# A change to a kernel

A Trainium2 kernel in raw Bass. Each change is traced through the code before it is run; then its result is given, and at the end why.

## The inputs

From the reference program:

~~~python
D_MODEL = 1024
BATCH = 1
SEQ = 512
DEPTH = 1
N_Q_HEADS = 8
N_KV_HEADS = 2
HEAD_DIM = 64
ATTN_WIDTH = N_Q_HEADS * HEAD_DIM
WINDOW = 128
BLOCK = 128
CONV_WIDTH = D_MODEL - ATTN_WIDTH
CONV_K = 3
QKV_COLS = (N_Q_HEADS + 2 * N_KV_HEADS) * HEAD_DIM
IN_COLS = QKV_COLS + 3 * CONV_WIDTH
N_EXPERTS = 32
TOP_K = 4
D_FF = D_MODEL
SWIGLU_ALPHA = 1.702
SWIGLU_LIMIT = 7.0
MOE_BLOCK = 128
EPS = 1e-5
kernel_name = "hymba_conv_swa_sink_alibi_moe"
_drawn_inputs = setup_inputs
def setup_inputs(seed: int = 0) -> dict:
    key = jax.random.key(seed)
    ks = jax.random.split(key, 16)
    f32 = jnp.float32
    nrm = lambda k, shape, scale: jax.random.normal(k, shape, f32) * scale
    return {
        'x': nrm(ks[0], (BATCH, SEQ, D_MODEL), 1.0),
        'g_mix': 1.0 + nrm(ks[1], (DEPTH, D_MODEL), 0.02),
        'w_in': nrm(ks[2], (DEPTH, D_MODEL, IN_COLS), D_MODEL ** -0.5),
        'conv_w': nrm(ks[3], (DEPTH, CONV_K, CONV_WIDTH), CONV_K ** -0.5),
        'sinks': nrm(ks[4], (DEPTH, N_Q_HEADS), 0.5),
        'g_attn_out': 1.0 + nrm(ks[5], (DEPTH, ATTN_WIDTH), 0.02),
        'g_conv_out': 1.0 + nrm(ks[6], (DEPTH, CONV_WIDTH), 0.02),
        'w_out': nrm(ks[7], (DEPTH, D_MODEL, D_MODEL), D_MODEL ** -0.5),
        'g_ffn': 1.0 + nrm(ks[8], (DEPTH, D_MODEL), 0.02),
        'w_router': nrm(ks[9], (DEPTH, D_MODEL, N_EXPERTS), D_MODEL ** -0.5),
        'b_router': nrm(ks[10], (DEPTH, N_EXPERTS), 0.01),
        'w1': nrm(ks[11], (DEPTH, N_EXPERTS, D_MODEL, 2 * D_FF), D_MODEL ** -0.5),
        'b1': nrm(ks[12], (DEPTH, N_EXPERTS, 2 * D_FF), 0.02),
        'w2': nrm(ks[13], (DEPTH, N_EXPERTS, D_FF, D_MODEL), D_FF ** -0.5),
        'b2': nrm(ks[14], (DEPTH, N_EXPERTS, D_MODEL), 0.02),
        'g_final': 1.0 + nrm(ks[15], (D_MODEL,), 0.02),
    }
def setup_inputs(seed=0):
    import zlib
    import numpy as np
    out = dict(_drawn_inputs(seed))
    spreads = {}
    factors = {'b1': 6.77, 'b2': 7.859, 'g_final': 2.865}
    for name, (base, spread) in spreads.items():
        noise = np.random.default_rng([zlib.crc32(name.encode()), seed]).standard_normal(out[name].shape)
        drawn = base * np.exp(spread * noise) if base else spread * noise
        out[name] = __import__('jax').numpy.asarray(drawn.astype(out[name].dtype))
    for name, factor in factors.items():
        out[name] = (out[name] * factor).astype(out[name].dtype)
    return out
~~~

## The kernel

This version passes the check below. Parts that the changes do not touch are left out, as marked.

~~~python
from contextlib import ExitStack
import concourse.bass as bass
from concourse import mybir
F32 = mybir.dt.float32
F32R = mybir.dt.float32r
BF16 = mybir.dt.bfloat16
I32 = mybir.dt.int32
U32 = mybir.dt.uint32
ALU = mybir.AluOpType
ACT = mybir.ActivationFunctionType
AX_X = mybir.AxisListType.X
P = 128
D = 1024
SEQ = 512
TB = SEQ // P
KT = D // P
HEADS, KV_HEADS, HD = 8, 2, 64
GRP = HEADS // KV_HEADS
AW = HEADS * HD
CW = D - AW
CT = CW // P
CONV_K = 3
QKV = (HEADS + 2 * KV_HEADS) * HD
CONV_COLS = 3 * CW
QKV_TILES = QKV // P
E = 32
TOPK = 4
FF = 1024
SLOT = 2 * FF
W2_SLOTS = 4
# ... lines 31 to 39 left out
ROWS = SEQ * TOPK
LIST_BLOCKS = SEQ // P
MAX_OVERFLOW = ROWS // (P + 1)
OVF_ROWS = 16
KINDS = "BBSS" + "BBS" * 9 + "S"
BIG = [kind == "B" for kind in KINDS]
N_BIG = sum(BIG)
HALF = P // 2
LIST_COLS = LIST_BLOCKS * E
# ... lines 49 to 56 left out
def layer_kernel(nc, x, g_mix, w_in, conv_w, sinks, g_attn_out, g_conv_out, w_out,
                 g_ffn, w_router, b_router, w1, b1, w2, b2, g_final, out):
    ctx = ExitStack()
    with ctx:
        def sb(name, shape, dt=F32):
            return ctx.enter_context(nc.sbuf_tensor(name, shape, dt))
        def sb_r(name, shape, offset, dt=F32R):
# ... lines 64 to 70 stand in the diff
        X = sb("X", [P, TB, D])
        xnT_lo = sb_r("xnT_lo", [P, TB, KT, P], nc.sbuf_base - TB * D * 4)
        gain_a = sb("gain_a", [P, D])
# ... lines 74 to 86 left out
        normed = sb("normed", [P, 2, D])
# ... lines 88 to 100 left out
        bias_split = sb("bias_split", [3 * E, 2 * FF + D], BF16)
# ... lines 102 to 133 left out
        tok_value = sb("tok_value", [P, TB, 2], BF16)
        tok_static = sb("tok_static", [P, 2], I32)
        where = sb("where", [P, 2 * E])
        row_f = sb("row_f", [P, TB, TOPK])
        first_row = sb("first_row", [P, TB])
        smaller = sb("smaller", [P, TB, TOPK, TOPK])
# ... lines 140 to 148 stand in the diff
        place_rank = sb("place_rank", [E, E])
# ... lines 150 to 155 left out
        ovf_m = sb("ovf_m", [E, 3, E])
# ... lines 157 to 159 left out
        ps = ctx.enter_context(nc.psum_tensor("ps", [P, 8, 512], F32))
        w_conv_sb = ring1[:, 0:KT * CONV_COLS].rearrange("p (k c) -> p k c", k=KT)
        w_lo_qkv = ring2_r[:, 0:KT * QKV].rearrange("p (k c) -> p k c", k=KT)
        w_lo_conv = ring1_r[:, 0:KT * CONV_COLS].rearrange("p (k c) -> p k c", k=KT)
        def weight_tile(m):
            if m < QKV_TILES:
                c0 = (AW, 0, P, 2 * P, 3 * P, AW + P)[m]
                raw, low, at = w_qkv_sb, w_lo_qkv, KT * QKV + (m % 2) * KT * P
            else:
                n, part = (m - QKV_TILES) // 3, (m - QKV_TILES) % 3
                c0 = (1, 2, 0)[part] * CW + n * P
                raw, low, at = w_conv_sb, w_lo_conv, ((n % 2) * 3 + part) * KT * P
# ... lines 172 to 174 left out
        bias_raw = ring1[0:3 * E, spare + HEADS * 2 * P:spare + HEADS * 2 * P + 2 * FF]
# ... lines 176 to 190 left out
        attn_sq, attn_sqs, conv_y = (early[:, n * SEQ:(n + 1) * SEQ] for n in range(3))
# ... lines 192 to 197 stand in the diff
        gated_y = normed
# ... lines 199 to 207 left out
        x_in = [sem(f"x_in{t}") for t in range(TB)]
# ... lines 209 to 221 stand in the diff
        negmax_ready, exp_done = sem("negmax_ready"), sem("exp_done")
# ... lines 223 to 226 left out
        pv_done, osq_ready, o_ready, osqs_ready, csqs_ready = sem("pv_done"), sem("osq_ready"), sem("o_ready"), sem("osqs_ready"), sem("csqs_ready")
# ... lines 228 to 234 stand in the diff
        pick_ready, tok_summed, sort_ready, order_done, order_ready = sem("pick_ready"), sem("tok_summed"), sem("sort_ready"), sem("order_done"), sem("order_ready")
        counts_done, nb_ready, prefix_done, ovf_ready, ovf_in = sem("counts_done"), sem("nb_ready"), sem("prefix_done"), sem("ovf_ready"), sem("ovf_in")
        ovf_stored = sem("ovf_stored")
        list_filled, list_written, slots_in, tok_ready = sem("list_filled"), sem("list_written"), sem("slots_in"), sem("tok_ready")
        slots_ready, sel_ready = sem("slots_ready"), sem("sel_ready")
        cur_copied, cur_ready = sem("cur_copied"), sem("cur_ready")
        rows_in, rows_cleared = sem("rows_in"), sem("rows_cleared")
# ... lines 242 to 249 left out
        rows_ovf, y_ovf = sem("rows_ovf"), sem("y_ovf")
# ... lines 251 to 298 left out
        def _(sp):
            with nc.allow_non_contiguous_dma(reason="small parameter columns"):
                for t in range(TB):
                    sp.dma_start(X[:, t, :], x[0, t * P:(t + 1) * P, :]).then_inc(x_in[t], 16)
                    if t == 0:
                        sp.dma_start(gain_a[:, :], g_mix[0].partition_broadcast(P)).then_inc(gains_in, 16)
# ... lines 305 to 331 stand in the diff
                sp.dma_start(w_out_sb[:, k, :], w_out_v[:, k, :]).then_inc(wout_early, 16)
            for part, k in enumerate(W_OUT_LATE):
# ... lines 334 to 340 stand in the diff
                src = w2[0, e].rearrange("(s k p) n -> p s k n", p=P, k=W2_K)
                sp.dma_start(ring[:, r, :].rearrange("p (k n) -> p k n", k=W2_K), src[:, k, :, :]).then_inc(slot_in[r], 16)
            def load(i, _parity):
# ... lines 344 to 347 left out
                for k in range(KT):
# ... lines 349 to 354 left out
                    elif i == 1 and k < W2_SLOTS:
                        if k == 0:
                            sp.wait_ge(rows_in, 16)
# ... lines 358 to 404 left out
        def _(pe):
# ... lines 406 to 433 left out
            def scores_of(n, odd):
# ... lines 435 to 443 left out
                for h in range(odd, HEADS, 2):
                    g, half, at = h // GRP, (h % 2) * HD, head_place(h)
# ... lines 446 to 613 left out
            def w1_big(parity, slot, piece):
                for c in range(4):
                    mm(ps[:, c, :], bias_sel[:, parity, :], bias_split[:, c * 512:(c + 1) * 512], start=True, stop=False)
                for k in range(KT):
# ... lines 618 to 620 left out
                    for c in range(4):
                        cols = slice(c * 512, (c + 1) * 512)
# ... lines 623 to 626 left out
            def w1_small(i, parity):
# ... lines 628 to 631 left out
                for k in range(KT):
                    _, r, loads = w1_slot(i, k)
                    pe.wait_ge(slot_in[r], loads * 16)
                    rows = blockT_raw[:, k % 4, k // 4 * HALF:(k // 4 + 1) * HALF]
# ... lines 636 to 641 left out
            def turn_act(i):
                pe.wait_ge(actv_ready, i + 1)
                if i == E - 1:
                    act_turned_read(i - 1)
                else:
                    rows_read(i + 1)
                turn(BIG[i], act_v, act_turned)
            def w2_big(parity, slot, piece, bank):
# ... lines 650 to 653 left out
                for s in range(W2_SLOTS):
# ... lines 655 to 657 left out
                    for k in range(W2_K):
                        a_hi, a_lo = actT_hi[:, s * W2_K + k, :], actT_lo[:, s * W2_K + k, :]
                        last = s == W2_SLOTS - 1 and k == W2_K - 1
                        for n in range(2):
                            cols = slice(k * D + n * 512, k * D + (n + 1) * 512)
# ... lines 663 to 691 left out
            def second_product(i, parity, bank):
                act_turned_read(i)
                if BIG[i]:
                    w2_big(parity, lambda k: w2_slot(i, k), lambda k: piece_no["w2", i, k], bank)
                else:
# ... lines 697 to 702 stand in the diff
                    if i >= 2:
                        pe.wait_ge(y_ready, i - 1)
# ... lines 705 to 711 stand in the diff
            pe.wait_ge(lin_ready, E)
            second_product(E - 1, 1, B_GLU)
            def overflow(o, i):
                pe.wait_ge(rows_ovf, (o + 1) * 16)
                pe.wait_ge(y_ready, i)
                pe.wait_ge(actT_lo_ready, (o + N_BIG) * 2)
                turn_rows(gathered, B_T).then_inc(rows_turned, 1)
# ... lines 719 to 727 left out
        def _(dve):
            v = nc.vector
            chain = [0]
            def then(ins):
                chain[0] += 1
                ins.then_inc(dve_step, 1)
                dve.wait_ge(dve_step, chain[0])
# ... lines 735 to 738 left out
            def low_tile(m):
                dve.wait_ge(tile_hi, m + 1)
                raw, low, high = weight_tile(m)
                v.tensor_tensor(low, raw, high.bitcast(F32), ALU.subtract).then_inc(tile_lo, 1)
            def low_xn(t):
                for b in range(2):
                    dve.wait_ge(xn_hi, 2 * t + b + 1)
                    half = slice(4 * b, 4 * b + 4)
                    v.tensor_tensor(xnT_lo[:, t, half, :], ps[:, 2 * (t % 2) + b, :].rearrange("p (k t) -> p k t", k=4),
                                    xnT_hi[:, half, t * P:(t + 1) * P].bitcast(F32), ALU.subtract).then_inc(xn_lo, 1)
# ... lines 749 to 751 left out
            for t in range(TB):
# ... lines 753 to 755 left out
                norm(X[:, t, :], normed[:, t % 2, :], gain_a[:, :], X_STD + t, X_R + t, xn_ready)
# ... lines 757 to 762 stand in the diff
            v.tensor_copy(kT[0:HD, 0, :], ps[0:HD, 4, :]).then_inc(k_ready, 1)
            v.tensor_copy(kT[HD:P, 1, :], ps[HD:P, 4, :]).then_inc(k_ready, 1)
# ... lines 765 to 775 stand in the diff
                low_tile(QKV_TILES + part)
            def attended(n):
                dve.wait_ge(osq_ready, n + 1)
                v.tensor_tensor(attnT[:, :, n * P:(n + 1) * P], ps[:, 6 + n % 2, :].rearrange("p (c t) -> p c t", c=CT),
                                g_attn[:, :].unsqueeze(2).to_broadcast([P, CT, P]), ALU.mult).then_inc(o_ready, 1)
                v.tensor_reduce(attn_sqs[:, n * P:(n + 1) * P], attn_sq[:, :].rearrange("p (c t) -> p t c", c=CT), AX_X, ALU.add).then_inc(osqs_ready, 1)
            def biased_scores(n, odd):
                s0 = 0 if n else P
                at = slice(odd * HEADS // 2, (odd + 1) * HEADS // 2)
# ... lines 785 to 789 left out
                dve.sem_inc(scores_read, 1)
# ... lines 791 to 794 left out
            def low_mix(t):
                dve.wait_ge(mix_hi, t + 1)
                rows = slice(t * P, (t + 1) * P)
# ... lines 798 to 801 left out
            for n in range(TB):
# ... lines 803 to 841 left out
                for c in (1, 3):
# ... lines 843 to 847 left out
                    if c == 1:
                        v.tensor_scalar(convT[:, n, :], conv_y[:, :], g_conv[:, n:n + 1], None, ALU.mult).then_inc(convT_ready, 1)
# ... lines 850 to 857 left out
            v.tensor_reduce(conv_sqs[:, :], conv_sq.rearrange("p c t -> p t c"), AX_X, ALU.add).then_inc(csqs_ready, 1)
            low_mix(1)
            dve.wait_ge(gstd_ready, 1)
            then(v.reciprocal(r_group[:, :, :].rearrange("p g t -> p (g t)"), stat[:, A_STD:A_STD + 2 * TB]))
# ... lines 862 to 868 stand in the diff
                                       in1=xt, op0=ALU.mult, op1=ALU.add).then_inc(x2_half, 1)
            def second_norm(t):
                dve.wait_ge(std2_ready, t + 1)
# ... lines 872 to 877 stand in the diff
                v.tensor_copy(xnT[:, 4:8, t * P:(t + 1) * P],
                              ps[:, 5, :].rearrange("p (k t) -> p k t", k=4)).then_inc(h2T_b, 1)
            def select(t):
# ... lines 881 to 884 left out
                v.tensor_scalar(rt_small[:, b, 0:1], top8[:, b, 0:1], -1.0, None, ALU.mult).then_inc(negtop_ready, 1)
# ... lines 886 to 889 left out
                with nc.allow_low_precision(reason="sums of zeros and ones, at most 4"):
                    then(v.tensor_reduce(chosen[:, t, :], onehot[:, t, :, :].rearrange("p k e -> p e k"), AX_X, ALU.add))
                    v.tensor_tensor(chosen_cum[:, t + 1, :], chosen_cum[:, t, :], chosen[:, t, :], ALU.add).then_inc(chosen_ready, 1)
# ... lines 893 to 923 left out
            select(TB - 1)
# ... lines 925 to 931 stand in the diff
            then(v.scalar_tensor_tensor(out=ovf_m[:, 0, :], in0=ps[0:E, 4, E:2 * E], scalar=float(E), in1=key_bonus[:, :], op0=ALU.mult, op1=ALU.add))
            then(v.scalar_tensor_tensor(out=col[KEY], in0=ps[0:E, 4, 0:1], scalar=float(E), in1=own_bonus[:, :], op0=ALU.mult, op1=ALU.add))
            then(v.tensor_scalar(ovf_m[:, 1, :], ovf_m[:, 0, :], col[KEY], None, ALU.is_gt))
# ... lines 935 to 941 left out
            dve.sem_inc(sort_ready, 1)
# ... lines 943 to 945 left out
            for n in range(2, LIST_BLOCKS):
                then(v.tensor_scalar(col[MORE], col[COUNT], float(n * P), None, ALU.is_gt))
                then(v.tensor_tensor(col[BLOCKS], col[BLOCKS], col[MORE], ALU.add))
            v.tensor_copy(ovf_nb16[:, :], col[BLOCKS].to_broadcast([E, OVF_ROWS])).then_inc(nb_ready, 1)
            dve.wait_ge(order_done, 1)
# ... lines 951 to 957 stand in the diff
                                            op0=ALU.mult, op1=ALU.add))
                then(v.tensor_tensor(picked[:, :, :, :], onehot[:, :, :, :], ranks[:, :, :].unsqueeze(2).to_broadcast([P, TB, TOPK, E]), ALU.mult))
                then(v.tensor_reduce(row_f[:, :, :], picked[:, :, :, :], AX_X, ALU.add))
# ... lines 961 to 963 left out
                then(v.tensor_reduce(row_f[:, :, :], picked[:, :, :, :], AX_X, ALU.add))
                then(v.tensor_tensor(smaller[:, :, :, :], row_f[:, :, :].unsqueeze(3).to_broadcast([P, TB, TOPK, TOPK]),
                                     row_f[:, :, :].unsqueeze(2).to_broadcast([P, TB, TOPK, TOPK]), ALU.is_gt))
# ... lines 967 to 985 stand in the diff
                then(v.tensor_tensor(m[:, 1, :], m[:, 1, :], m[:, 2, :], ALU.mult))
                then(v.tensor_reduce(f[:, 1:2], m[:, 1, :], AX_X, ALU.add))
# ... lines 988 to 997 left out
                v.tensor_copy(ovf_tab[:, :], f[:, 0:OVF_W]).then_inc(ovf_ready, 1)
            def low_rows(i):
                for b in range(2):
                    dve.wait_ge(rows_hi, i * 2 + b + 1)
                    half = slice(4 * b, 4 * b + 4)
                    v.tensor_tensor(blockT_lo[:, half, :], ps_t[b], blockT_hi[:, half, :].bitcast(F32), ALU.subtract).then_inc(rows_lo, 1)
            def low_act(i):
                for b in range(2):
                    dve.wait_ge(actT_hi_ready, i * 2 + b + 1)
                    half = slice(4 * b, 4 * b + 4)
                    v.tensor_tensor(actT_lo[:, half, :], ps_t[b], actT_hi[:, half, :].bitcast(F32), ALU.subtract).then_inc(actT_lo_ready, 1)
# ... lines 1009 to 1015 left out
            def low_w2(i, ks):
                if BIG[i]:
                    for k in ks:
                        low_piece(w2_slot(i, k)[1], piece_no["w2", i, k], k % HI)
# ... lines 1020 to 1023 left out
            def product(i, big):
                dve.wait_ge(glu_ready, i + 1)
                dve.wait_ge(lin_ready, i + 1)
                v.scalar_tensor_tensor(out=width(lin_c, big), in0=width(lin_c, big), scalar=1.0, in1=width(glu_c, big),
                                       op0=ALU.add, op1=ALU.mult).then_inc(prod_ready, 1)
            def activated(i, big):
                dve.wait_ge(prod_ready, i + 1)
                dve.wait_ge(sig_ready, i + 1)
                if not (isinstance(i, int) and i == 0):
                    dve.wait_ge(act_turned, i)
                v.tensor_tensor(width(act_v, big), width(lin_c, big), width(sig, big), ALU.mult).then_inc(actv_ready, 1)
            def elementwise(i, _parity):
                if i and BIG[i - 1]:
                    low_act(i - 1)
                low_w1(i, range(HI - 1, KT))
                if i:
                    low_w2(i - 1, range(W2_SLOTS - 1))
                clamped(i, BIG[i], 2 * (w1_slot(i, KT - 1)[0] + 1))
                if i < E - 1 and BIG[i + 1]:
                    low_rows(i + 1)
                product(i, BIG[i])
                if i:
                    low_w2(i - 1, range(W2_SLOTS - 1, W2_SLOTS))
                activated(i, BIG[i])
                if i < E - 1:
# ... lines 1049 to 1057 stand in the diff
            list_entries()
# ... lines 1059 to 1066 left out
            def add_row(k, t):
# ... lines 1068 to 1070 left out
                v.tensor_tensor(X[:, t, :], X[:, t, :], y_rows[:, k, t, :], ALU.add).then_inc(sum_ready, 1)
# ... lines 1072 to 1099 left out
        def _(act):
            a = nc.scalar
            chain = [0]
            def then(ins):
                chain[0] += 1
                ins.then_inc(act_step, 1)
                act.wait_ge(act_step, chain[0])
# ... lines 1107 to 1111 left out
            def high_tile(m):
# ... lines 1113 to 1116 left out
                elif m == QKV_TILES:
                    act.wait_ge(conv_in, 16 * KT)
# ... lines 1119 to 1121 left out
                raw, _, high = weight_tile(m)
                a.activation(high, raw, ACT.Copy).then_inc(tile_hi, 1)
            def high_xn(t):
                act.wait_ge(xn_turned, t + 1)
                for b in range(2):
                    a.activation(xnT_hi[:, 4 * b:4 * b + 4, t * P:(t + 1) * P], ps[:, 2 * (t % 2) + b, :].rearrange("p (k t) -> p k t", k=4),
                                 ACT.Copy).then_inc(xn_hi, 1)
# ... lines 1129 to 1131 left out
            for t in range(TB):
                act.wait_ge(x_in[t], 16)
                row_std(X[:, t, :], waste, D, X_SUM + t, X_STD + t, std_ready)
# ... lines 1135 to 1150 stand in the diff
            for part in range(3):
                high_tile(QKV_TILES + part)
            act.wait_ge(vT_turned, 1)
            a.activation(v_sb, ps[:, 6, :].rearrange("p (t d) -> p t d", t=TB), ACT.Copy).then_inc(proj_act, 1)
# ... lines 1155 to 1159 left out
            def high_w_out(order):
                if order == 0:
                    act.wait_ge(wout_early, 16 * len(W_OUT_EARLY))
                    act.wait_ge(biases_ready, 2)
# ... lines 1164 to 1171 left out
            def high_mix(t):
                act.wait_ge(o_ready, t + 1)
                act.wait_ge(convT_ready, CT)
                rows = slice(t * P, (t + 1) * P)
# ... lines 1176 to 1217 left out
            def turned_h2(t):
                act.wait_ge(h2_turned, t + 1)
                a.activation(xnT[:, 0:4, t * P:(t + 1) * P], ps[:, 4, :].rearrange("p (k t) -> p k t", k=4),
                             ACT.Copy).then_inc(h2T_a, 1)
# ... lines 1222 to 1226 left out
            for t in range(TB):
# ... lines 1228 to 1231 left out
                row_std(X[:, t, :], waste, D, H_SUM + t, H_STD + t, std2_ready)
# ... lines 1233 to 1239 stand in the diff
                for b in range(2):
                    if big:
                        a.activation(high[:, 4 * b:4 * b + 4, :], ps_t[b], ACT.Copy).then_inc(done, 1)
                    else:
                        a.activation(raw[:, 2 * b:2 * b + 2, :], ps_t[0][:, 2 * b:2 * b + 2, :], ACT.Copy).then_inc(done, 1)
# ... lines 1245 to 1247 left out
            def turned_act(i, big):
                act.wait_ge(act_turned, i + 1)
                turned(big, actT_hi, actT_raw, actT_hi_ready)
# ... lines 1251 to 1262 left out
            def high_w2(i, ks):
                if BIG[i]:
                    for k in ks:
                        _, r, loads = w2_slot(i, k)
                        high_piece(r, loads, piece_no["w2", i, k], k % HI)
# ... lines 1268 to 1272 left out
            def result(i, parity, y):
                act.wait_ge(slot_used, 2 * (w2_slot(i, W2_SLOTS - 1)[0] + 1))
                if i == 0:
                    act.wait_ge(slots_ready, 1)
                elif i >= 2:
                    act.wait_ge(y_out[parity], i // 2 * 16)
                a.activation(width(gated_y[:, parity, :], BIG[i]), width(y, BIG[i]), ACT.Copy,
                             scale=slots[:, 0 if BIG[i] else LIST_BLOCKS, i, 1:2].bitcast(F32)).then_inc(y_ready, 1)
            def evacuate(i, parity):
                if i >= 2:
                    result(i - 2, parity, ps_y)
                if i:
                    turned_act(i - 1, BIG[i - 1])
                high_w1(i, range(HI, KT))
                if i:
                    high_w2(i - 1, range(W2_SLOTS))
                if i < E - 1:
                    high_rows(i + 1, BIG[i + 1])
                sigmoid(i, BIG[i])
# ... lines 1292 to 1296 left out
            act.wait_ge(h2_stored, 16 * TB)
# ... lines 1298 to 1325 left out
        def _(pool):
            g = nc.gpsimd
            chain = [0]
            def then(ins):
                chain[0] += 1
                ins.then_inc(pool_step, 1)
                pool.wait_ge(pool_step, chain[0])
# ... lines 1333 to 1353 left out
            pool.sem_inc(alibi_ready, 1)
# ... lines 1355 to 1362 left out
                then(keep_unless_zero(expert_sel[:, :], -s * E, [[-1, E]], 1, 1.0))
# ... lines 1364 to 1371 stand in the diff
                            pattern=[[0, 1]], channel_multiplier=1)
            then(g.iota(key_bonus[:, :], [[-1, E]], base=E - 1, channel_multiplier=0, allow_small_or_imprecise_dtypes=True))
# ... lines 1374 to 1384 left out
            pool.sem_inc(consts_ready, 1)
            def select(parity, place):
# ... lines 1387 to 1430 stand in the diff
                    g.indirect_dma_start(y_dram, bass.IndirectOffsetOnAxis(slots[:, 0, i, 0:1], 0), gated_y[:, parity, :], None,
                                         bounds_check=last_row, oob_is_err=False).then_inc(y_out[parity], 16)
                else:
                    g.indirect_dma_start(y_halves, bass.IndirectOffsetOnAxis(slots[:, LIST_BLOCKS, i, 0:1], 0), gated_y[:, parity, 0:512], None,
                                         bounds_check=last_half_row, oob_is_err=False).then_inc(y_out[parity], 16)
            pool.wait_ge(h2_stored, 16 * TB)
            pool.wait_ge(rows_cleared, 1)
            pool.wait_ge(tok_ready, 1)
# ... lines 1439 to 1443 left out
            for t in range(TB):
                for k in range(TOPK):
                    g.indirect_dma_start(list_dram, bass.IndirectOffsetOnAxis(row_i[:, t, k:k + 1], 0), entry[:, t, k, :], None,
                                         bounds_check=SEQ * E - 1, oob_is_err=False).then_inc(list_written, 16)
            pool.wait_ge(list_written, 16 * TB * TOPK)
            g.dma_start(slots[:, 0:LIST_BLOCKS, :, :].rearrange("p b e w -> p b (e w)"),
                        list_dram.rearrange("(b p e) w -> p b (e w)", p=P, e=E)).then_inc(slots_in, 16)
            for half in range(2):
# ... lines 1452 to 1459 stand in the diff
                if i < E - 2:
                    pool.wait_ge(rows_turned, i + 2)
                    fetch(i + 2)
# ... lines 1463 to 1469 stand in the diff
                    g.dma_start(ovf_row[0:1, :], ovf_dram.rearrange("(a o) w -> a (o w)", a=1)).then_inc(ovf_in, 16)
# ... lines 1471 to 1475 left out
            def overflow(o, i):
                low = pool.value_load(ovf_row[0:1, bass.ds(o * OVF_W + 1, 1)], min_val=0, max_val=LIST_COLS - 1)
# ... lines 1478 to 1491 stand in the diff
                                     bounds_check=last_row, oob_is_err=False).then_inc(y_ovf, 16)
                pool.wait_ge(y_ovf, (o + 1) * 16)
            overflow_blocks(pool, overflow_count(pool), overflow)
            pool.sem_inc(all_scattered, 1)
# ... lines 1496 to 1512 left out
~~~

## The check

Each version is built for the chip and then run in the instruction-level simulator with its race detector on. The run must end, and the outputs must be finite and agree with the reference within bounds. A version can fail by a data race, a semaphore race, a deadlock, NaN or inf, wrong values, a read of memory that it has not written, or a refusal by the build. The simulator fills memory that was never written with NaN and refuses most reads of bytes that still belong to an earlier tile.

## Change 1, to the kernel above

~~~diff
--- before.py
+++ after.py
@@ -64,7 +64,7 @@
             return nc.alloc_sbuf_tensor_at(name, shape, dt, offset=offset)
         def sem(name):
             return ctx.enter_context(nc.semaphore(name))
-        h2_dram = nc.dram_tensor("h2_rows", (SEQ, D), F32).ap()
+        h2_dram = nc.dram_tensor("h2_rows", (ROWS, D), F32).ap()
         list_dram = nc.dram_tensor("slot_list", (SEQ * E, 2), I32).ap()
         y_dram = nc.dram_tensor("expert_rows", (ROWS, D), F32).ap()
         ovf_dram = nc.dram_tensor("overflow_table", (OVF_ROWS, OVF_W), I32).ap()
@@ -140,9 +140,7 @@
         row_i = sb("row_i", [P, TB, TOPK], I32)
         entry = sb("entry", [P, TB, TOPK, 2], I32)
         slots = sb("slots", [P, LIST_BLOCKS + 1, E, 2], I32)
-        slot_tok = sb("slot_tok", [P, LIST_COLS + E], I32)
         cur_slot = sb("cur_slot", [P, 2], I32)
-        cur_tok = sb("cur_tok", [P, 1], I32)
         half_col = sb("half_col", [P, 1])
         key_bonus = sb("key_bonus", [E, E])
         own_bonus = sb("own_bonus", [E, 1])
@@ -192,6 +190,8 @@
         u_pad = early[:, 3 * SEQ:]
         conv_sqs = u_pad[:, 0:SEQ]
         upper = scores[:, HEADS // 2:, :].rearrange("p h s -> p (h s)")
+        h2_copies = h2_dram.rearrange("(t p k) n -> t p k n", p=P, k=TOPK)
+        bias_parts = ((bias_raw, 0), (upper[0:3 * E, :], 2 * FF))
         onehot = upper[:, 0:TB * TOPK * E].rearrange("p (t k e) -> p t k e", t=TB, k=TOPK)
         picked = upper[:, TB * TOPK * E:].rearrange("p (t k e) -> p t k e", t=TB, k=TOPK)
         gathered = scores[:, 0:HEADS // 2, :].rearrange("p h s -> p (h s)")
@@ -209,13 +209,13 @@
         gains_in, small_in = sem("gains_in"), sem("small_in")
         qkv_in, conv_in, wout_early, wout_late = sem("qkv_in"), sem("conv_in"), sem("wout_early"), sem("wout_late")
         bias1_in, bias2_in, gfinal_in = sem("bias1_in"), sem("bias2_in"), sem("gfinal_in")
+        bias_hi, bias_mid, bias_res = sem("bias_hi"), sem("bias_mid"), sem("bias_res")
         slot_in = [sem(f"slot_in{r}") for r in range(RING)]
         dve_step, act_step, pool_step = sem("dve_step"), sem("act_step"), sem("pool_step")
         consts_ready, alibi_ready, biases_ready = sem("consts_ready"), sem("alibi_ready"), sem("biases_ready")
         std_ready, xn_ready, xn_turned = sem("std_ready"), sem("xn_ready"), sem("xn_turned")
         xn_hi, xn_lo = sem("xn_hi"), sem("xn_lo")
         tile_hi, tile_lo = sem("tile_hi"), sem("tile_lo")
-        x_again = [sem(f"x_again{t}") for t in range(TB)]
         k_ready, k_doubled = sem("k_ready"), sem("k_doubled")
         proj_done, proj_act, proj_dve = sem("proj_done"), sem("proj_act"), sem("proj_dve")
         scores_done, scores_read = sem("scores_done"), sem("scores_read")
@@ -228,7 +228,7 @@
         sums_done, gstd_ready = sem("sums_done"), sem("gstd_ready")
         wout_hi, wout_lo, mix_hi, mix_lo = sem("wout_hi"), sem("wout_lo"), sem("mix_hi"), sem("mix_lo")
         oproj_done, x2_half, std2_ready, h2_ready = sem("oproj_done"), sem("x2_half"), sem("std2_ready"), sem("h2_ready")
-        h2_turned, h2_stored = sem("h2_turned"), sem("h2_stored")
+        h2_turned, h2_stored, h2_copied = sem("h2_turned"), sem("h2_stored"), sem("h2_copied")
         h2T_a, h2T_b = sem("h2T_a"), sem("h2T_b")
         logits_done, negtop_ready, gexp_ready = sem("logits_done"), sem("negtop_ready"), sem("gexp_ready")
         chosen_ready, rank_done, placed, entries_ready = sem("chosen_ready"), sem("rank_done"), sem("placed"), sem("entries_ready")
@@ -305,27 +305,26 @@
                 w_in_v = w_in[0].rearrange("(k p) c -> p k c", p=P)
                 for k in range(0, KT, 2):
                     sp.dma_start(w_qkv_sb[:, k:k + 2, :], w_in_v[:, k:k + 2, 0:QKV]).then_inc(qkv_in, 16)
+                for g in range(3):
+                    sp.dma_start(bias_raw[g * E:(g + 1) * E, :], b1[0]).then_inc(bias1_in, 16)
+                for g in range(3):
+                    sp.dma_start(upper[g * E:(g + 1) * E, :], b2[0]).then_inc(bias2_in, 16)
+                for k in range(KT):
+                    sp.dma_start(w_conv_sb[:, k, :], w_in_v[:, k, QKV:]).then_inc(conv_in, 16)
                 for odd in range(2):
                     sp.dma_start(sink_b[:, odd * HEADS // 2:(odd + 1) * HEADS // 2],
                                  sinks[0].rearrange("(a b) -> b a", b=2)[odd].partition_broadcast(P)).then_inc(small_in, 16)
                 sp.dma_start(g_attn[:, :], g_attn_out[0].rearrange("(c p) -> p c", p=P)).then_inc(small_in, 16)
                 sp.dma_start(conv_wc[:, :, :], conv_w[0].rearrange("w (c p) -> p w c", p=P)).then_inc(small_in, 16)
                 sp.dma_start(g_conv[:, :], g_conv_out[0].rearrange("(c p) -> p c", p=P)).then_inc(small_in, 16)
-                for k in range(KT):
-                    sp.dma_start(w_conv_sb[:, k, :], w_in_v[:, k, QKV:]).then_inc(conv_in, 16)
                 sp.dma_start(gain_ffn[:, :], g_ffn[0].partition_broadcast(P)).then_inc(small_in, 16)
                 sp.dma_start(w_rt[:, :, :], w_router[0].rearrange("(k p) e -> p k e", p=P)).then_inc(small_in, 16)
                 sp.dma_start(b_rt[:, :], b_router).then_inc(small_in, 16)
-            for g in range(3):
-                sp.dma_start(bias_raw[g * E:(g + 1) * E, :], b1[0]).then_inc(bias1_in, 16)
             sp.wait_ge(xn_ready, TB)
             sp.dma_start(gain_a[:, :], g_final.partition_broadcast(P)).then_inc(gfinal_in, 16)
             sp.wait_ge(k_ready, 2)
             sp.dma_start(kT[HD:P, 0, :], kT[0:HD, 0, :]).then_inc(k_doubled, 16)
             sp.dma_start(kT[0:HD, 1, :], kT[HD:P, 1, :]).then_inc(k_doubled, 16)
-            sp.wait_ge(biases_ready, 1)
-            for g in range(3):
-                sp.dma_start(bias_raw[g * E:(g + 1) * E, 0:D], b2[0]).then_inc(bias2_in, 16)
             w_out_v = w_out[0].rearrange("(k p) n -> p k n", p=P)
             sp.wait_ge(part_done, 3 * (CT - 1))
             for k in W_OUT_EARLY:
@@ -334,7 +333,7 @@
                 sp.wait_ge(part_done, 3 * (CT - 1) + part + 1)
                 sp.dma_start(w_out_sb[:, k, :], w_out_v[:, k, :]).then_inc(wout_late, 16)
             for t in range(TB):
-                sp.dma_start(X[:, t, :], x[0, t * P:(t + 1) * P, :]).then_inc(x_again[t], 16)
+                sp.dma_start(X[:, t, :], x[0, t * P:(t + 1) * P, :]).then_inc(x_in[t], 16)
             def load_w1(e, k, r):
                 sp.dma_start(ring[:, r, :], w1[0, e][k * P:(k + 1) * P, :]).then_inc(slot_in[r], 16)
             def load_w2(e, k, r):
@@ -697,6 +696,8 @@
                     w2_small(i, parity, bank)
             def compute(i, parity):
                 first_product(i, parity)
+                if i == 1:
+                    turn_act(0)
                 if i < E - 1:
                     turn_block(i + 1)
                 if i:
@@ -705,7 +706,7 @@
                     else:
                         pe.wait_ge(ovf_ready, 1)
                     second_product(i - 1, 1 - parity, B_Y)
-                turn_act(i)
+                    turn_act(i)
             pe.wait_ge(biases_ready, 2)
             turn_block(0)
             expert_blocks(compute)
@@ -757,6 +758,17 @@
                 if t >= 1:
                     low_xn(t - 1)
             low_xn(TB - 1)
+            def bias_rest(part):
+                raw, at = bias_parts[part]
+                cols = slice(at, at + raw.shape[1])
+                dve.wait_ge(bias_hi, part + 1)
+                v.tensor_tensor(bias_split[E:2 * E, cols], raw[E:2 * E, :], bias_split[E:2 * E, cols], ALU.subtract)
+                v.tensor_tensor(raw[2 * E:3 * E, :], raw[2 * E:3 * E, :], bias_split[2 * E:3 * E, cols], ALU.subtract).then_inc(bias_res, 1)
+            def bias_low(part):
+                raw, at = bias_parts[part]
+                cols = slice(at, at + raw.shape[1])
+                dve.wait_ge(bias_mid, part + 1)
+                v.tensor_tensor(bias_split[2 * E:3 * E, cols], raw[2 * E:3 * E, :], bias_split[2 * E:3 * E, cols], ALU.subtract).then_inc(biases_ready, 1)
             low_tile(0)
             low_tile(1)
             dve.wait_ge(proj_done, 1)
@@ -765,11 +777,15 @@
             dve.wait_ge(k_ready, 2)
             dve.sem_inc(proj_dve, 1)
             low_tile(2)
+            bias_rest(0)
             low_tile(3)
+            bias_low(0)
             dve.wait_ge(proj_done, 3)
             v.tensor_copy(qT[:, 1, :], ps[:, 6, :]).then_inc(proj_dve, 1)
             low_tile(4)
+            bias_rest(1)
             low_tile(5)
+            bias_low(1)
             dve.wait_ge(proj_done, 5)
             v.tensor_copy(qT[:, 3, :], ps[:, 4, :]).then_inc(proj_dve, 1)
             for part in range(3):
@@ -862,7 +878,7 @@
             def residual(t, n):
                 dve.wait_ge(oproj_done, 2 * t + n + 1)
                 if n == 0:
-                    dve.wait_ge(x_again[t], 16)
+                    dve.wait_ge(x_in[t], 32)
                 xt = X[:, t, n * 512:(n + 1) * 512]
                 then(v.scalar_tensor_tensor(out=xt, in0=ps[:, 2 * n, :], scalar=r_group[:, 0, t:t + 1], in1=xt, op0=ALU.mult, op1=ALU.add))
                 v.scalar_tensor_tensor(out=xt, in0=ps[:, 2 * n + 1, :], scalar=r_group[:, 1, t:t + 1],
@@ -872,6 +888,7 @@
                 if t >= 2:
                     dve.wait_ge(h2_turned, t - 1)
                     dve.wait_ge(h2_stored, 16 * t)
+                    dve.wait_ge(h2_copied, 16 * t)
                 norm(X[:, t, :], normed[:, t % 2, :], gain_ffn[:, :], H_STD + t, H_R + t, h2_ready)
             def turned_h2(t):
                 dve.wait_ge(h2_turned, t + 1)
@@ -925,7 +942,7 @@
             place(TB - 1)
             gates(TB - 1)
             dve.wait_ge(tok_summed, 1)
-            v.tensor_scalar(tok_static[:, :], ps[:, 5, 0:2], 4096.0, None, ALU.add).then_inc(tok_ready, 1)
+            v.tensor_scalar(tok_static[:, :], ps[:, 5, 0:2], 16384.0, None, ALU.add).then_inc(tok_ready, 1)
             COUNT, KEY, RANK, PLACE, SMALL, LIMIT_C, MORE, BLOCKS = range(8)
             col = [sort_f[:, n:n + 1] for n in range(8)]
             dve.wait_ge(counts_done, 1)
@@ -951,7 +968,10 @@
             v.tensor_copy(order_row[:, :], ps[0:1, 5, 2 * E:3 * E]).then_inc(order_ready, 1)
             dve.wait_ge(cur_ready, 2)
             v.tensor_copy(expert_sel[:, :], ps[0:3 * E, 5, 3 * E:4 * E]).then_inc(sel_ready, 1)
-            then(v.tensor_copy(where[:, :], ps[:, 5, 4 * E:6 * E]))
+            v.tensor_copy(where[:, :], ps[:, 5, 4 * E:6 * E])
+            dve.wait_ge(prefix_done, 1)
+            then(v.tensor_copy(ovf_m[0:OVF_ROWS, 0:2, :].rearrange("p a e -> p (a e)"), ps[0:OVF_ROWS, 4, 6 * E:8 * E]))
+            dve.sem_inc(ovf_ready, 1)
             def list_entries():
                 by_place = where[:, 0:E].unsqueeze(1)
                 then(v.scalar_tensor_tensor(out=ranks[:, :, :], in0=ranks[:, :, :], scalar=float(E), in1=by_place.to_broadcast([P, TB, E]),
@@ -967,19 +987,8 @@
                 then(v.tensor_reduce(row_f[:, :, :], smaller[:, :, :, :], AX_X, ALU.add))
                 v.tensor_tensor(entry[:, :, :, 0:1].rearrange("p t k w -> p t (k w)"), row_f[:, :, :], first_row[:, :].unsqueeze(2).to_broadcast([P, TB, TOPK]),
                                 ALU.add).then_inc(entries_ready, 1)
-            def slot_table():
-                dve.wait_ge(slots_in, 48)
-                lines = slots[:, :, :, :].rearrange("p b e w -> p (b e) w")
-                half_lines, half_tok = lines[:, LIST_COLS:, 0:1], slot_tok[:, LIST_COLS:].unsqueeze(2)
-                then(v.tensor_scalar(slot_tok[:, :].unsqueeze(2), lines[:, :, 0:1], 2, None, ALU.logical_shift_right))
-                then(v.tensor_scalar(half_tok, half_tok, 2.0, half_col[:, :], ALU.mult, ALU.add))
-                then(v.tensor_scalar(half_lines, half_lines, 2.0, half_col[:, :], ALU.mult, ALU.add))
-                dve.sem_inc(slots_ready, 1)
             def overflow_table():
                 m, f = ovf_m[0:OVF_ROWS, :, :], ovf_f
-                dve.wait_ge(prefix_done, 1)
-                then(v.tensor_copy(m[:, 0:2, :].rearrange("p a e -> p (a e)"), ps[0:OVF_ROWS, 4, 6 * E:8 * E]))
-                dve.sem_inc(ovf_ready, 1)
                 then(v.tensor_scalar(m[:, 2, :], m[:, 0, :], iota_o[:, 0:1], None, ALU.is_le))
                 then(v.tensor_reduce(f[:, 0:1], m[:, 2, :], AX_X, ALU.add))
                 then(v.tensor_scalar(f[:, 0:1], f[:, 0:1], float(E - 1), None, ALU.min))
@@ -1049,9 +1058,8 @@
                     low_w1(i + 1, range(HI - 1))
                 else:
                     low_w2(i, range(2))
-                if i == 0:
+                if i == 2:
                     overflow_table()
-                    slot_table()
             low_w1(0, range(2))
             low_rows(0)
             low_w1(0, range(2, HI - 1))
@@ -1135,16 +1143,28 @@
                 if t >= 1:
                     high_xn(t - 1)
             high_xn(TB - 1)
+            def bias_high(part):
+                raw, at = bias_parts[part]
+                act.wait_ge((bias1_in, bias2_in)[part], 48)
+                a.activation(bias_split[:, at:at + raw.shape[1]], raw, ACT.Copy).then_inc(bias_hi, 1)
+            def bias_middle(part):
+                raw, at = bias_parts[part]
+                act.wait_ge(bias_res, part + 1)
+                a.activation(bias_split[2 * E:3 * E, at:at + raw.shape[1]], raw[2 * E:3 * E, :], ACT.Copy).then_inc(bias_mid, 1)
             high_tile(0)
             high_tile(1)
             high_tile(2)
+            bias_high(0)
             act.wait_ge(proj_done, 2)
             a.activation(qT[:, 0, :], ps[:, 5, :], ACT.Copy).then_inc(proj_act, 1)
             high_tile(3)
+            bias_middle(0)
             high_tile(4)
+            bias_high(1)
             act.wait_ge(proj_done, 4)
             a.activation(qT[:, 2, :], ps[:, 7, :], ACT.Copy).then_inc(proj_act, 1)
             high_tile(5)
+            bias_middle(1)
             act.wait_ge(proj_done, 6)
             a.activation(c_gate, ps[:, 5, :], ACT.Copy).then_inc(vT_ready, 1)
             act.sem_inc(proj_act, 1)
@@ -1233,7 +1253,8 @@
                 if t >= 1:
                     gate_exp(t - 1)
                 act.wait_ge(h2_ready, t + 1)
-                act.dma_start(h2_dram[t * P:(t + 1) * P, :], normed[:, t % 2, :]).then_inc(h2_stored, 16)
+                act.dma_start(h2_copies[t, :, 0, :], normed[:, t % 2, :]).then_inc(h2_stored, 16)
+                act.dma_start(h2_copies[t, :, 1:TOPK, :], normed[:, t % 2, :].unsqueeze(1).to_broadcast([P, TOPK - 1, D])).then_inc(h2_copied, 16)
             turned_h2(TB - 1)
             gate_exp(TB - 1)
             def turned(big, high, raw, done):
@@ -1364,8 +1385,8 @@
             g.iota(iota_e[:, :], [[1, E]], base=0, channel_multiplier=0, allow_small_or_imprecise_dtypes=True)
             g.iota(iota_o[:, :], [[0, 1]], base=0, channel_multiplier=1, allow_small_or_imprecise_dtypes=True)
             g.iota(first_row[:, :], [[P * TOPK, TB]], base=0, channel_multiplier=TOPK, allow_small_or_imprecise_dtypes=True)
-            g.iota(tok_value[:, :, 0:1], [[0, TB], [0, 1]], base=0, channel_multiplier=1, allow_small_or_imprecise_dtypes=True)
-            g.iota(tok_value[:, :, 1:2], [[P, TB], [0, 1]], base=-4096, channel_multiplier=0, allow_small_or_imprecise_dtypes=True)
+            g.iota(tok_value[:, :, 0:1], [[0, TB], [0, 1]], base=0, channel_multiplier=TOPK, allow_small_or_imprecise_dtypes=True)
+            g.iota(tok_value[:, :, 1:2], [[P * TOPK, TB], [0, 1]], base=-16384, channel_multiplier=0, allow_small_or_imprecise_dtypes=True)
             g.iota(expert_no[:, :], [[0, 1]], base=0, channel_multiplier=1, allow_small_or_imprecise_dtypes=True)
             then(g.memset(half_col[:, :], 1.0))
             g.affine_select(out=half_col[:, :], in_=half_col[:, :], compare_op=ALU.is_ge, fill=0.0, base=-HALF,
@@ -1387,44 +1408,27 @@
                 g.tensor_copy(bias_sel[:, parity, :], expert_sel[:, place].to_broadcast([3 * E, P])).then_inc(cur_ready, 1)
             for b in range(2):
                 select(b, slice(b, b + 1))
-            def split(cols, n):
-                raw = bias_raw[:, 0:n]
-                for s in range(3):
-                    for q in range(s, 3):
-                        then(g.tensor_copy(bias_split[q * E:(q + 1) * E, cols:cols + n], raw[q * E:(q + 1) * E, :]))
-                    if s < 2:
-                        for q in range(s + 1, 3):
-                            then(g.tensor_tensor(raw[q * E:(q + 1) * E, :], raw[q * E:(q + 1) * E, :],
-                                                 bias_split[q * E:(q + 1) * E, cols:cols + n], ALU.subtract))
-            pool.wait_ge(bias1_in, 48)
-            split(0, 2 * FF)
-            pool.sem_inc(biases_ready, 1)
-            pool.wait_ge(bias2_in, 48)
-            split(2 * FF, D)
-            pool.sem_inc(biases_ready, 1)
             pool.wait_ge(probs_turned, GRP * TB)
             g.memset(gathered, 0.0).then_inc(rows_cleared, 1)
             pool.wait_ge(pv_done, 2 * TB)
             g.memset(ones_row[:, :], 1.0)
             g.iota(iota_r[:, :], [[1, P]], base=-1024, channel_multiplier=0, allow_small_or_imprecise_dtypes=True).then_inc(consts_ready, 1)
-            last_token, last_row = pool.to_reg(SEQ - 1), pool.to_reg(ROWS - 1)
-            last_half_token, last_half_row = pool.to_reg(2 * SEQ - 1), pool.to_reg(2 * ROWS - 1)
+            last_row = pool.to_reg(ROWS - 1)
+            last_half_row = pool.to_reg(2 * ROWS - 1)
             h2_halves = h2_dram.rearrange("t (h n) -> (t h) n", h=2)
             y_halves = y_dram.rearrange("t (h n) -> (t h) n", h=2)
             slots_flat = slots[:, 0:LIST_BLOCKS, :, :].rearrange("p b e w -> p (b e) w")
             def fetch(i):
                 if i < 2:
                     rows = tok_static[:, i:i + 1]
-                elif BIG[i]:
-                    rows = slot_tok[:, i:i + 1]
                 else:
-                    rows = slot_tok[:, LIST_COLS + i:LIST_COLS + i + 1]
+                    rows = slots[:, 0 if BIG[i] else LIST_BLOCKS, i, 0:1]
                 if BIG[i]:
                     g.indirect_dma_start(gathered, None, h2_dram, bass.IndirectOffsetOnAxis(rows, 0),
-                                         bounds_check=last_token, oob_is_err=False).then_inc(rows_in, 16)
+                                         bounds_check=last_row, oob_is_err=False).then_inc(rows_in, 16)
                 else:
                     g.indirect_dma_start(gathered[:, 0:512], None, h2_halves, bass.IndirectOffsetOnAxis(rows, 0),
-                                         bounds_check=last_half_token, oob_is_err=False).then_inc(rows_in, 16)
+                                         bounds_check=last_half_row, oob_is_err=False).then_inc(rows_in, 16)
             def scatter(i, parity):
                 pool.wait_ge(y_ready, i + 1)
                 if BIG[i]:
@@ -1452,8 +1456,11 @@
                 g.dma_start(slots[half * HALF:(half + 1) * HALF, LIST_BLOCKS, :, :].rearrange("p e w -> p (e w)"),
                             list_dram.rearrange("(b e) w -> b (e w)", e=E)[0:HALF, :]).then_inc(slots_in, 16)
             pool.wait_ge(slots_in, 48)
-            pool.wait_ge(slots_ready, 1)
+            half_lines = slots[:, LIST_BLOCKS, :, 0:1]
+            then(g.tensor_scalar(half_lines, half_lines, 2.0, half_col[:, :], ALU.mult, ALU.add))
+            pool.sem_inc(slots_ready, 1)
             pool.wait_ge(sel_ready, 1)
+            pool.wait_ge(h2_copied, 16 * TB)
             def move(i, parity):
                 if i >= 2:
                     scatter(i - 2, parity)
@@ -1463,7 +1470,7 @@
                 if 0 < i < E - 1:
                     pool.wait_ge(w2_begun, 2 * i)
                     select(1 - parity, slice(i + 1, i + 2))
-                if i == 1:
+                if i == 4:
                     pool.wait_ge(ovf_ready, 2)
                     g.dma_start(ovf_dram, ovf_tab[:, :]).then_inc(ovf_stored, 16)
                     pool.wait_ge(ovf_stored, 16)
@@ -1478,14 +1485,12 @@
                 high = pool.value_load(ovf_row[0:1, bass.ds(o * OVF_W + 3, 1)], min_val=0, max_val=LIST_COLS - 1)
                 place = pool.value_load(ovf_row[0:1, bass.ds(o * OVF_W + 4, 1)], min_val=0, max_val=E - 1)
                 for n, (half, at) in enumerate(((slice(0, HALF), low), (slice(HALF, P), high))):
-                    g.tensor_copy(cur_tok[half, :], slot_tok[half, bass.ds(at, 1)]).then_inc(cur_copied, 1)
-                    pool.wait_ge(cur_copied, o * 4 + 2 * n + 1)
                     g.tensor_copy(cur_slot[half, :].unsqueeze(1), slots_flat[half, bass.ds(at, 1), :]).then_inc(cur_copied, 1)
-                    pool.wait_ge(cur_copied, o * 4 + 2 * n + 2)
+                    pool.wait_ge(cur_copied, o * 2 + n + 1)
                 select(0, bass.ds(place, 1))
                 pool.sem_inc(slot_ready, 1)
-                g.indirect_dma_start(gathered, None, h2_dram, bass.IndirectOffsetOnAxis(cur_tok[:, :], 0),
-                                     bounds_check=last_token, oob_is_err=False).then_inc(rows_ovf, 16)
+                g.indirect_dma_start(gathered, None, h2_dram, bass.IndirectOffsetOnAxis(cur_slot[:, 0:1], 0),
+                                     bounds_check=last_row, oob_is_err=False).then_inc(rows_ovf, 16)
                 pool.wait_ge(y_ready, i + 1)
                 pool.sem_inc(scatter_begun, 1)
                 g.indirect_dma_start(y_dram, bass.IndirectOffsetOnAxis(cur_slot[:, 0:1], 0), gated_y[:, 0, :], None,
~~~

### Trace

1. The hunks in order.
 - `h2_dram` grows from (SEQ, D) to (ROWS, D).
 - `slot_tok` and `cur_tok` are dropped.
 - `h2_copies` and `bias_parts` are new. The second bias part lies in `upper`, the odd half of `scores`.
 - Semaphores `bias_hi`, `bias_mid`, `bias_res` and `h2_copied` are added; `x_again` goes.
 - SP loads b1 and b2 early, and reloads x on `x_in[t]`.
 - PE `compute` moves `turn_act(0)` from the end of trip 0 to trip 1, after `first_product(1, ...)`.
 - DVE gains `bias_rest` and `bias_low`, waits `x_in[t]` at 32 and `h2_copied`, and uses offset 16384.
 - The `ovf_m` copy moves before `list_entries`, `slot_table` goes, and `overflow_table` moves to i == 2.
 - ACT gains `bias_high` and `bias_middle`, and a second h2 DMA.
 - Pool changes the `tok_value` steps, drops `split`, fetches from `slots`, doubles the half lines itself, moves the overflow store to i == 4, and waits `cur_copied` at 2 per block.

2. Shapes. `onehot` takes 4*4*32 = 512 columns of `upper`, and `picked` views the rest with the same factors, so `upper` has 1024 columns = D. Part 1 therefore fills bias_split columns 2048..3071, its exact end. `h2_copies` divides 2048 rows as 4*128*4, so token t*128+p is copied to rows 4*token..4*token+3. A list entry indexing expert row 4*token+k thus fetches the right token. Bounds `last_row` = 2047 and `last_half_row` = 4095 match.

3. Do the bias steps form a cycle?
 - ACT runs high tiles 0, 1, 2, `bias_high(0)`, high 3, `bias_middle(0)`, high 4, `bias_high(1)`, high 5, `bias_middle(1)`.
 - DVE runs low 2, `bias_rest(0)` (bias_hi 1), low 3, `bias_low(0)` (bias_mid 1), low 4, `bias_rest(1)` (bias_hi 2), low 5, `bias_low(1)` (bias_mid 2).
 - `bias_middle(0)` needs bias_res 1, which comes after low 2 only. `bias_middle(1)` needs bias_res 2, which precedes low 5.
 - Every wait points to an earlier item of the other engine, so the printed lines show no cycle.

4. Are the bias values and hazards sound? Rows 32..63 become bf16(raw-hi). Rows 64..95 keep raw-hi in fp32, are rounded by ACT into bias_split, and DVE then stores the remainder. `bias_low` reads `raw` written by DVE itself. The Trainium skill warns that the DRAIN does not make such a read safe without a semaphore. The route bias_res to ACT to bias_mid supplies one. Both parts give `biases_ready` 2, as PE waits for. The writers of `scores` in attention are in left-out lines; nothing printed but the bias steps touches `upper` before `bias_low(1)`.

5. `x_in[t]` reused: can the wait at 16 be met by the reload? The reload is issued after `sp.wait_ge(part_done, ...)`. The conv products behind that need xn, which needs ACT's `row_std` after its wait at 16. The first count is consumed before the second DMA starts, and 32 then means both have landed.

6. h2 copies. `normed` slot t % 2 is rewritten at t = 2 after h2_stored 32 and h2_copied 32, which is both DMAs of t = 0 and t = 1 in full. The source repeats with step 0, which the Trainium skill's DMA page allows; the destination names each element once. Pool waits `h2_stored` and `h2_copied` at 64 before `move`. The early static fetches read tokens at row 4*token, copy k = 0, covered by `h2_stored`.

7. Token numbers. p*4 is at most 508 with 7 significant bits. -16384+512t is a multiple of 512 with quotient at most 32. Both are exact in bf16, and adding 16384 restores the index exactly.

8. Overflow pieces. ovf_ready 1 now comes after `prefix_done`, before the experts. ovf_ready 2 comes at the end of DVE trip 2, while Pool needs it in trip 4. `cur_copied` counts 1 and 2 at o = 0, then 3 and 4 at o = 1: 2o+n+1 agrees.

9. PE order in the expert loop. Before: first(0), turn_block(1), turn_act(0), first(1), and so on. After: trip 0 is first(0), turn_block(1); trip 1 is first(1), turn_act(0), turn_block(2), second(0), turn_act(1). Trips from 2 on are unchanged. Who awaits `act_turned` 1, and what does first(1) need?

10. ACT trip 1 is `evacuate(1, 1)`. With i = 1 there is no `result`; the first call is `turned_act(0, BIG[0])`, which begins `act.wait_ge(act_turned, i + 1)`, that is act_turned >= 1. Only afterwards comes `high_w1(1, range(HI, KT))`. The only source of act_turned 1 is PE's `turn(BIG[i], act_v, act_turned)` in `turn_act(0)`, now behind first(1).

11. DVE trip 1 is `elementwise(1, 1)`. BIG[0] is true (KINDS begins "BBSS"), so it starts with `low_act(0)`, waiting `actT_hi_ready` 1. ACT gives that inside `turned(...)` after act_turned 1. Only then does `low_w1(1, range(HI - 1, KT))` run. Trip 0 prepared just `low_w1(1, range(HI - 1))`.

12. Does first(1) need those late pieces? BIG[1] is true, so it is the big product: `w1_big` loops `for k in range(KT)` over split high and low pieces. Its wait lines are left out, but the low pieces are produced only by `low_w1`.
 - HI's value is left out too. Suppose HI is 8: `range(HI, KT)` is empty on ACT, yet `range(HI - 1, KT)` still holds k = 7 on DVE.
 - For HI = 4, pieces 3..7 would be missing low parts and 4..7 high parts.
 - Only HI above KT would empty both. That would mean nine or more fp32 pieces of 2048 columns, 8 KiB each (72 KiB per partition) beside the weight rings, and a depth beyond the eight pieces of a w1 block; `k % HI` shows buffers meant to be reused.

13. The cycle, then: PE in first(1) waits for low piece k = 7 (or earlier). DVE is in `low_act(0)` waiting for actT_hi_ready. ACT is in `turned_act(0)` waiting for act_turned 1. PE gives act_turned only after first(1). Could another engine break it? SP only fills ring slots, and Pool never increments any of the three. In the old order `turn_act(0)` needed actv_ready 1 and rows_read(1), both from trip 0, so it closed before first(1).

14. Would a hazard be met earlier? Steps 3 to 8 found none on printed lines. Pool's `then(g.tensor_scalar(half_lines, ...))` reads and writes SBUF after slots_in 48, and ACT's `result(0)` waits `slots_ready`; that closes.

15. Weighing: the data paths and counts of the other edits hold. The PE move is a wait cycle over PE, ACT and DVE on every schedule, since each engine's program order is fixed. Left-out lines matter only for HI and the piece waits. The forecast is a hang in expert trip 1.

Verdict before the run: it deadlocks (chance of passing: 5 in 100).

### Result

The version deadlocked.

~~~text
DeadlockException: Deadlock detected!
simulate(): machine quiescent with 54 timeline(s) still parked — deadlock:
  core 0 I-10879: parked on SemWait { wait: SyncWait { sync_type: semaphore, id: 223, ant_name: Some("act_turned"), wait_mode: sem_ge_imm, wait_value: Some(1), wait_reg: None }, receive_overhead_ns: 8 }
  core 0 I-12273: parked on SemWait { wait: SyncWait { sync_type: semaphore, id: 211, ant_name: Some("rows_turned"), wait_mode: sem_ge_imm, wait_value: Some(3), wait_reg: None }, receive_overhead_ns: 8 }
  core 0 I-12595: parked on SemWait { wait: SyncWait { sync_type: semaphore, id: 216, ant_name: Some("slot_used"), wait_mode: sem_ge_imm, wait_value: Some(24), wait_reg: None }, receive_overhead_ns: 0 }
  core 0 I-3999: parked on SemWait { wait: SyncWait { sync_type: semaphore, id: 215, ant_name: Some("lo_ready"), wait_mode: sem_ge_imm, wait_value: Some(12), wait_reg: None }, receive_overhead_ns: 29 }
[cut]
~~~

## Trying a fix

Step 13 found it: the cut message parks one wait on act_turned at 1, as in turned_act(0), and another on lo_ready at 12, likely first(1)'s piece wait. The misplaced turn_act(0) needs trip 0's unconditional place back, ahead of first(1).

~~~diff
--- before.py
+++ after.py
@@ -697,6 +697,4 @@
             def compute(i, parity):
                 first_product(i, parity)
-                if i == 1:
-                    turn_act(0)
                 if i < E - 1:
                     turn_block(i + 1)
@@ -707,5 +705,5 @@
                         pe.wait_ge(ovf_ready, 1)
                     second_product(i - 1, 1 - parity, B_Y)
-                    turn_act(i)
+                turn_act(i)
             pe.wait_ge(biases_ready, 2)
             turn_block(0)
~~~

With `turn_act(i)` at the end of every trip, act_turned reaches 1 before first(1), so ACT and DVE can prepare the late pieces. The bias split, the h2 copies and the direct fetch stay. The remaining risk is in parts the hang hid: overflow_table at trip 2, its store at trip 4, and scatters and overflow gathers with the new indices. Their counts agree on the printed lines, which outweighs the unseen ones. Chance of passing: 88 in 100.

The patched version passed the check.

The run confirms that this order ends without a wait cycle and that the rest of the change passes in the simulator; the patched version was not run on a chip. The patch cures the fault and gives up the late `turn_act(0)`: PE again waits for `actv_ready` 1 before first(1). The trip 1 order in `evacuate` and `elementwise` was another place to look for a fix. The reading of `lo_ready` was a guess at left-out wait lines.

## Why change 1 failed

The deciding rule comes from the code: a wait cannot be met by an instruction queued behind a wait that depends on it. Before the change, `turn_act(0)` closed trip 0 with inputs from trip 0 alone, so `act_turned` 1 was given before PE asked for the late pieces of block 1. The waits are real semaphore waits in fixed engine streams, so a chip would hang too (not run).

The trace in hindsight. Steps 9 to 13 decided the case and hold, by setting PE's new order beside ACT's `turned_act(0, BIG[0])` and DVE's `low_act(0)`. Step 12 rested on left-out lines, HI and the piece waits, and reasoned over HI values. If each piece counts once, `lo_ready` 12 against 8 + 3 = 11 fits its HI = 4 case, with PE lacking the low piece k = 3. Pool's `rows_turned` 3 fits `fetch(3)` in trip 1 needing `turn_block(2)`. The bias, h2-copy, token and overflow edits of steps 2 to 8 stand untouched in the patched version, which passes in the simulator.

To carry over. When a step that signals other engines is moved behind other work on its own engine, find every wait that needs that signal, directly or through another engine. Then check that nothing the work now ahead of it waits for is queued behind one of those waits.
